# A change to a kernel

A Trainium2 kernel in raw Bass for eight cores. Each change is traced through the code before it is run; then its result is given, and at the end why.

## The inputs

From the reference program:

~~~python
D_MODEL = 1024
BATCH = 8
SEQ = 2048
DEPTH = 1
MEM_LEN = 256
RET_HEADS = 4
RET_DK = 256
RET_DV = 512
RET_CHUNK = 128
ROPE_BASE = 10000.0
DIFF_HEADS = 8
DIFF_D = 64
Q_BLOCK = 128
MEM_HEADS = 4
MEM_D = 256
D_FF = 2816
FFN_RES = 0.5
EPS = 1e-6
NEG = -1e30
N_BRANCH = 3
RET_QK_W = RET_HEADS * RET_DK
RET_V_W = RET_HEADS * RET_DV
DIFF_QK_W = DIFF_HEADS * 2 * DIFF_D
DIFF_V_W = DIFF_HEADS * 2 * DIFF_D
MEM_Q_W = MEM_HEADS * MEM_D
IN_SPLITS = (RET_QK_W, RET_QK_W, RET_V_W, RET_V_W, DIFF_QK_W, DIFF_QK_W, DIFF_V_W, MEM_Q_W, N_BRANCH * D_MODEL)
IN_WIDTH = sum(IN_SPLITS)
kernel_name = "hybrid_retention_diffattn_memory_macaron"
def setup_inputs(seed: int = 0) -> dict:
    key = jax.random.key(seed)
    ks = jax.random.split(key, 32)
    f32 = jnp.float32
    def normal(k, shape, scale):
        return jax.random.normal(k, shape, f32) * scale
    def gain(k, shape):
        return 1.0 + 0.02 * jax.random.normal(k, shape, f32)
    L = DEPTH
    start = jax.random.randint(ks[2], (BATCH, 1), 0, 1024)
    positions = (start + jnp.arange(SEQ)[None, :]).astype(jnp.int32)
    return {
        "x": normal(ks[0], (BATCH, SEQ, D_MODEL), 1.0),
        "mem": normal(ks[1], (BATCH, MEM_LEN, D_MODEL), 1.0),
        "positions": positions,
        "g_ffn1": gain(ks[3], (L, D_MODEL)),
        "w_ffn1_in": normal(ks[4], (L, D_MODEL, 2 * D_FF), D_MODEL ** -0.5),
        "w_ffn1_out": normal(ks[5], (L, D_FF, D_MODEL), D_FF ** -0.5),
        "g_mix": gain(ks[6], (L, D_MODEL)),
        "w_in": normal(ks[7], (L, D_MODEL, IN_WIDTH), D_MODEL ** -0.5),
        "g_diff_q": gain(ks[8], (L, DIFF_D)),
        "g_diff_k": gain(ks[9], (L, DIFF_D)),
        "lam_q1": normal(ks[10], (L, DIFF_D), 0.1),
        "lam_k1": normal(ks[11], (L, DIFF_D), 0.1),
        "lam_q2": normal(ks[12], (L, DIFF_D), 0.1),
        "lam_k2": normal(ks[13], (L, DIFF_D), 0.1),
        "g_diff_out": gain(ks[14], (L, 2 * DIFF_D)),
        "g_mem_q": gain(ks[15], (L, MEM_D)),
        "g_mem_k": gain(ks[16], (L, MEM_D)),
        "g_mem": gain(ks[17], (L, D_MODEL)),
        "w_mem_kv": normal(ks[18], (L, D_MODEL, 2 * MEM_Q_W), D_MODEL ** -0.5),
        "w_br_ret": normal(ks[19], (L, RET_V_W, D_MODEL), RET_V_W ** -0.5),
        "w_br_diff": normal(ks[20], (L, DIFF_V_W, D_MODEL), DIFF_V_W ** -0.5),
        "w_br_mem": normal(ks[21], (L, MEM_Q_W, D_MODEL), MEM_Q_W ** -0.5),
        "w_o": normal(ks[22], (L, D_MODEL, D_MODEL), D_MODEL ** -0.5),
        "g_ffn2": gain(ks[23], (L, D_MODEL)),
        "w_ffn2_in": normal(ks[24], (L, D_MODEL, 2 * D_FF), D_MODEL ** -0.5),
        "w_ffn2_out": normal(ks[25], (L, D_FF, D_MODEL), D_FF ** -0.5),
    }
~~~

## The kernel

This version passes the check below. Parts that the changes do not touch are left out, as marked.

~~~python
import math
from contextlib import ExitStack
import numpy as np
import ml_dtypes
import concourse.bass as bass
import concourse.mybir as mybir
from concourse.bass_utils import run_bass_kernel_spmd
F32 = mybir.dt.float32
BF16 = mybir.dt.bfloat16
I32 = mybir.dt.int32
AF = mybir.ActivationFunctionType
ALU = mybir.AluOpType
S = 2048
D = 1024
KC = 8
DFF = 2816
NT = 4
TT = 512
EPS = 1e-6
NCORES = 8
LAM_INIT = 0.8 - 0.6 * math.exp(0.0)
GAMMA = [1.0 - 2.0 ** (-5.0 - h) for h in range(4)]
# ... lines 23 to 27 left out
OFF_DQ, OFF_DK, OFF_DV, OFF_MQ, OFF_GT = 6144, 7168, 8192, 9216, 10240
# ... lines 29 to 31 left out
CB_ID, CB_O1024, CB_BD64, CB_O256, CB_ONE, CB_TRI, CB_N = 0, 128, 256, 384, 512, 640, 768
# ... lines 33 to 35 left out
    def __init__(self, name, rng=None, bank=False):
# ... lines 37 to 39 left out
        self.rng = rng
        self.bank = bank
        self.under = []
        self.claimed = rng is None
# ... lines 44 to 46 left out
class Op:
    __slots__ = ("eng", "fn", "reads", "writes", "cost", "lat", "sig", "fuse", "tab", "dma")
    def __init__(self, eng, fn, reads, writes, cost, lat=0.0, signal=True, fuse=True, tab=None, dma=None):
        self.eng, self.fn, self.reads, self.writes = eng, fn, reads, writes
        self.cost, self.lat, self.sig, self.fuse, self.tab, self.dma = cost, lat, signal, fuse, tab, dma
class Prog:
    SEM_LAT = 0.06
    def __init__(self, nc, es):
# ... lines 55 to 57 left out
        self.sems = [es.enter_context(nc.semaphore("s_" + n)) for n in ENG_NAMES]
        self.dma_sem_ids = {}
        for q in ("sp", "pool"):
            ids = []
            for i in range(NDMA_SEM):
                ids.append(len(self.sems))
                self.sems.append(es.enter_context(nc.semaphore(f"d_{q}{i}")))
# ... lines 65 to 75 left out
    def buf(self, name, rng=None, bank=False):
# ... lines 77 to 84 left out
    def _need(self, ename, tok):
# ... lines 86 to 91 left out
        assert val <= self.count[sid], f"wait for unsignalled token {tok} (count {self.count[sid]})"
        sn = self.snap.get(tok)
        if sn is not None:
            for i in range(self.nclk):
                if sn[i] > c[i]:
                    c[i] = sn[i]
        if c[sid] < val:
            c[sid] = val
        return True
    def _deps(self, ename, reads, writes):
# ... lines 102 to 107 stand in the diff
                deps.extend(t for t in b.readers if t[0] != me)
        for b in writes:
            if b.last_w is not None:
                deps.append(b.last_w)
            deps.extend(b.readers)
            if not b.claimed:
                for o in b.under:
                    if o.claimed:
                        if o.last_w is not None:
# ... lines 117 to 181 left out
        need = [tok for tok in deps if self._need(eng, tok)]
        fused = None
        if need and op.fuse and eng in ("act", "dve"):
# ... lines 185 to 224 left out
class Sched:
# ... lines 226 to 229 left out
        self.flags = set()
    def spawn(self, gen, prio):
        st = [prio, self.seq, gen, None]
        self.seq += 1
        self.live.append(st)
        self._step(st)
# ... lines 236 to 241 left out
    def run(self):
        P = self.P
# ... lines 244 to 270 left out
    def get(self):
        free = [i for i in self.ids if i not in self.held]
        i = free[0]
        self.held.add(i)
        self.ids.remove(i)
        self.ids.append(i)
        return i
    def put(self, i):
        self.held.discard(i)
# ... lines 280 to 282 left out
        self.plan, self.src, self.where = [], {}, {}
# ... lines 284 to 286 left out
    def add(self, tag, ap, n):
        self.plan.append(tag)
        self.src[tag] = (ap, n)
# ... lines 290 to 299 left out
    def take(self, tag):
        k = self.where[tag]
        return self.tiles[k], self.bufs[k]
    def give(self, tag):
        self.avail.append(self.where.pop(tag))
        self.pump()
def build_program():
    nc = bass.Bass("TRN2", target_bir_lowering=False)
    es = ExitStack()
    with es:
# ... lines 310 to 325 left out
        lamv_d = din("lamv", [1, 384])
# ... lines 327 to 330 left out
        P = Prog(nc, es)
        sch = Sched(P)
        flags = sch.flags
# ... lines 334 to 341 left out
        def fixed(name, n, dt):
            return alloc(es, name, [128, n], dt)[0]
        class Lay:
            def __init__(self, base):
                self.base = base
            def __enter__(self):
                self.st = ExitStack()
                self.st.__enter__()
                cursor[0] = region0[0]
                if self.base > region0[0]:
                    self.pad(self.base - region0[0])
                assert cursor[0] == self.base
                return self
            def __exit__(self, *a):
                self.st.__exit__(None, None, None)
                cursor[0] = self.base
                return False
            def pad(self, n):
                alloc(self.st, f"pad{len(P.ranged)}_{cursor[0]}", [128, n // 4], F32)
            def one(self, name, n, dt, parts=1):
                t, a = alloc(self.st, name, [128, n], dt)
                step = size_of([128, n], dt) // parts
                bs = [P.buf(f"{name}.{i}", (a + i * step, a + (i + 1) * step)) for i in range(parts)]
                return t, (bs[0] if parts == 1 else bs)
            def many(self, name, k, n, dt):
                both = [self.one(f"{name}{i}", n, dt) for i in range(k)]
                return [b[0] for b in both], [b[1] for b in both]
# ... lines 369 to 381 stand in the diff
        wts = [fixed(f"wbuf{i}", 4096, BF16) for i in range(4)]
        b_const = Buf("const")
        b_cbf = Buf("cbf")
        b_eps = Buf("eps")
        b_cret = Buf("cret")
        b_lam = Buf("lam")
        b_gdo = Buf("gdo")
# ... lines 389 to 391 left out
        dssb = [Buf(f"dss{i}") for i in range(4)]
        drcb = [Buf(f"drc{i}") for i in range(4)]
        hTb = [[Buf(f"hT{t}_{k}") for k in range(KC)] for t in range(NT)]
        W = Weights(P, wts, [Buf(f"wbuf{i}") for i in range(4)])
        nsq_s, nrs_s = Slots(range(2)), Slots(range(2))
        def hs(t, k):
            return hT[:, t * 4096 + k * 512:t * 4096 + (k + 1) * 512]
        def hcol(t, k, c):
            return hT[:, t * 4096 + k * 512 + c * 128:t * 4096 + k * 512 + (c + 1) * 128]
        base = cursor[0]
        region0[0] = base
        XB, YB = base, base + 66560
        SB = YB + 32768
        with Lay(XB) as L:
            xT, xTb = L.one("xT", NT * KC * TT, F32, NT * KC)
        with Lay(XB) as L:
            RT, RTb = L.one("RT", NT * 16 * TT, BF16, NT * 4)
        with Lay(XB) as L:
            MO, MOb = L.one("MO", NT * 8 * TT, BF16, NT)
# ... lines 411 to 416 stand in the diff
        with Lay(YB) as L:
            Y, Yb = L.one("Ysum", NT * 8 * TT, BF16, NT * 8)
        with Lay(YB) as L:
            cosT, cosb = L.one("cosT", S, F32, NT)
            sinT, sinb = L.one("sinT", S, F32, NT)
            qr, qrb, kr, krb, kT, kTb, sgt, sgtb = [], [], [], [], [], [], [], []
            for i in range(2):
                for lst, bl, nm, n, dt in ((qr, qrb, "qr", 1024, BF16), (kr, krb, "kr", 1024, BF16),
                                           (kT, kTb, "kT", 1024, BF16), (sgt, sgtb, "sgt", 512, F32)):
                    t_, b_ = L.one(f"{nm}{i}", n, dt)
# ... lines 427 to 437 left out
        with Lay(SB) as L:
            vR, vRb = [], []
            for i in range(2):
                t_, b_ = L.one(f"vR{i}", 4 * TT, BF16, 4)
# ... lines 442 to 444 left out
            for i in range(2):
                t_, b_ = L.one(f"sgR{i}", 4 * TT, BF16, 4)
# ... lines 447 to 453 left out
        with Lay(SB) as L:
# ... lines 455 to 459 left out
            gsb, gsbb = L.many("gsb", 2, TT, F32)
            mqn, mqnb = L.many("mqn", 2, 2 * TT, BF16)
            EM, EMb = L.many("EM", 4, TT, BF16)
        with Lay(SB) as L:
            dq, dqb, dk, dkb = [], [], [], []
            for i in range(2):
                t_, b_ = L.one(f"dq{i}", S, BF16, 4)
                dq.append(t_)
                dqb.append(b_)
                t_, b_ = L.one(f"dk{i}", S, BF16, 4)
                dk.append(t_)
                dkb.append(b_)
            qraw, qrawb = L.many("qraw", 2, TT, F32)
# ... lines 473 to 478 stand in the diff
                dO.append(t_)
                dOb.append(b_)
        pw = [es.enter_context(nc.psum_tensor(f"pw{i}", [128, 1024], F32)) for i in range(4)]
        bkb = [Buf(f"bank{i}", bank=True) for i in range(8)]
        banks_held = set()
        def bk(i):
            return pw[i // 2][:, (i % 2) * 512:(i % 2) * 512 + 512]
        def pool_of(*ids):
            return Slots(ids, banks_held)
        identb = cbf[:, CB_ID:CB_ID + 128]
        ones_d = cbf[:, CB_O1024:CB_O1024 + 128]
        bd64 = cbf[:, CB_BD64:CB_BD64 + 128]
        ones256 = cbf[:, CB_O256:CB_O256 + 128]
        ones1 = cbf[:, CB_ONE:CB_ONE + 128]
        tri = cbf[:, CB_TRI:CB_TRI + 128]
        def mm(out, lhsT, rhs, start, stop, reads, writes, n, sig=None, group=True):
            kw = {} if group else {"skip_group_check": True}
            return Op("pe", lambda e: e.matmul(out, lhsT=lhsT, rhs=rhs, start=start, stop=stop, **kw),
                      reads, writes, max(n, 140) / 2400.0 + 0.003, 0.17, signal=stop if sig is None else sig)
# ... lines 498 to 500 left out
        def act(out, in_, func, reads, writes, n, **kw):
            ptr = sum(not isinstance(kw.get(k, 0.0), (int, float)) for k in ("bias", "scale"))
            c = 0.10 + n / 1200.0 + 0.093 * ptr + (0.19 if "accum_out" in kw else 0.0)
            return Op("act", lambda e: e.activation(out=out, in_=in_, func=func, **kw), reads, writes, c, 0.08,
                      fuse=("accum_out" not in kw), tab=TABS.get(func))
        def stt(out, in0, scalar, in1, op0, op1, reads, writes, n, **kw):
            return Op("dve", lambda e: e.scalar_tensor_tensor(out=out, in0=in0, scalar=scalar, in1=in1, op0=op0, op1=op1,
                                                              **kw), reads, writes, 0.16 + n / 960.0,
                      fuse=("accum_out" not in kw))
        def tt(out, in0, in1, op, reads, writes, n, fast=False, eng="dve"):
            c = 0.16 + n / (1920.0 if fast else 960.0)
            if eng == "pool":
                c = 0.2 + n / 500.0
            return Op(eng, lambda e: e.tensor_tensor(out=out, in0=in0, in1=in1, op=op), reads, writes, c)
        def ts(out, in0, s1, s2, op0, op1, reads, writes, n, fast=False):
            c = 0.16 + n / (1920.0 if fast else 960.0)
            if op1 is None:
                return Op("dve", lambda e: e.tensor_scalar(out=out, in0=in0, scalar1=s1, scalar2=None, op0=op0),
                          reads, writes, c)
            return Op("dve", lambda e: e.tensor_scalar(out=out, in0=in0, scalar1=s1, scalar2=s2, op0=op0, op1=op1),
                      reads, writes, c)
        def cp(out, in_, reads, writes, n, fast=False):
            return Op("dve", lambda e: e.tensor_copy(out=out, in_=in_), reads, writes,
                      0.16 + n / (1920.0 if fast else 960.0))
        def spdma(out, in_, reads, writes, nbytes):
            return Op("sp", lambda e: e.dma_start(out=out, in_=in_), reads, writes, 0.35, dma=nbytes / 190e3)
        def flag(f):
            return lambda: f in flags
        def plan_ffn(tag, wa, wb):
            for b in range(11):
                W.add((tag, "a", b), wa[b], 4096)
                if b % 2 == 1 or b == 10:
                    W.add((tag, "b", b // 2), wb[b // 2][:, 0:(4096 if b < 10 else 2048)], 4096 if b < 10 else 2048)
        def win_blk(c0):
# ... lines 535 to 542 stand in the diff
        for h in range(4):
            W.add(("rqk", h), win_d[h], 4096)
            W.add(("rv", h), win_blk(OFF_RV + h * 512), 4096)
            W.add(("rg", h), win_blk(OFF_RG + h * 512), 4096)
        plan_merge("mr", wbr_d, 4, 0)
        for i in range(4):
            W.add(("mkv", i), wkv_d[i], 4096)
        for i in range(2):
            W.add(("mq", i), win_blk(OFF_MQ + i * 512), 4096)
# ... lines 552 to 559 stand in the diff
        plan_ffn("f2", w2a_d, w2b_d)
        def wv(t, k, n=512):
            return t[:, k * n:(k + 1) * n]
        ms_pool = pool_of(7)
        def norm(xap, xb, t, gcol, done):
# ... lines 565 to 587 left out
        def ffn(tag, xap, xb, after):
# ... lines 589 to 597 left out
            def add(o, t, c, last):
                yield stt(xap(t, c), bk(o), 0.5, xap(t, c), ALU.mult, ALU.add, [bkb[o], xb(t, c)], [xb(t, c)], TT)
                f_out.put(o)
                if last:
                    flags.add((tag, "xc", t, c))
            def outp(pb, t, us, keys):
                wt, wb = W.take((tag, "b", pb))
# ... lines 605 to 633 left out
            for b in range(11):
                wt, wb = W.take((tag, "a", b))
# ... lines 636 to 664 left out
        def x2(t, k):
            src, o = (x2l, t) if t < 2 else (x2h, t - 2)
# ... lines 667 to 670 left out
        def load_consts():
            yield Op("dve", lambda e: e.memset(epsc[:, :], EPS), [], [b_eps], 0.1)
            yield Op("dve", lambda e: e.memset(onec[:, :], 1.0), [], [b_eps], 0.1)
            for t in range(NT):
                parts = 4 if t == 0 else 2
                n = KC // parts
                for i in range(parts):
                    if t == 0 and i == 1:
                        yield spdma(cbf[:, :], cbf_d[:, :], [], [b_cbf], 200000)
                        yield spdma(pvec[:, :], pvec_d[:, :], [], [b_const], 32768)
                    sl = slice(i * n * TT, (i + 1) * n * TT)
                    yield spdma(xT[:, t * 4096 + i * n * TT:t * 4096 + (i + 1) * n * TT], x_d[t][:, sl], [],
                                [x1b(t, k) for k in range(i * n, i * n + n)], n << 18)
                sch.spawn(norm(lambda k, t=t: x1(t, k), lambda k, t=t: x1b(t, k), t, PV_GFFN1, ("f1", "h", t)), 3)
# ... lines 685 to 691 stand in the diff
                yield tt(lamt[:, :], lamv[:, i * 128:i * 128 + 64], lamv[:, i * 128 + 64:i * 128 + 128], ALU.mult,
                         [lamvb], [lamtb], 64)
                yield Op("dve", lambda e, i=i: e.reduce_sum(out=lcol[:, i:i + 1], in_=lamt[:, :],
                                                            axis=mybir.AxisListType.X), [lamtb], [b_lam], 0.2)
# ... lines 696 to 702 stand in the diff
                ang, ta, tb, kf = rp[0], rp[1], rp[2], rp[3]
                ki = kf[:, :].bitcast(I32)
                yield ts(ang[:, :], posi[:, :], pvec[:, PV_INV:PV_INV + 1], None, ALU.mult, None, [posb, b_const],
                         [rpb[0]], TT)
                for which, dst, db in ((0, sinT, sinb), (1, cosT, cosb)):
                    if which == 1:
                        yield ts(ang[:, :], ang[:, :], math.pi / 2.0, None, ALU.add, None, [rpb[0]], [rpb[0]], TT, True)
                    yield ts(ki, ang[:, :], 1.0 / TWO_PI, None, ALU.mult, None, [rpb[0]], [rpb[3]], TT, True)
                    yield stt(ta[:, :], ki, -CW1, ang[:, :], ALU.mult, ALU.add, [rpb[3], rpb[0]], [rpb[1]], TT)
# ... lines 712 to 816 left out
        def r_tail(o, u, h, t, pp, c):
# ... lines 818 to 831 left out
            pb = bk(b).bitcast(BF16)
# ... lines 833 to 840 left out
        def r_core():
            st_pool = pool_of(5, 6)
            for h in range(4):
                for t in range(NT):
# ... lines 845 to 852 left out
                    for c in range(4):
# ... lines 854 to 877 left out
                        if n < 15:
# ... lines 879 to 882 left out
                            for dc in range(2):
                                j = ((n + 1) % 2) * 2 + dc
                                yield act(stbf[j][:, :], bk(st[dc]), AF.Copy, [bkb[st[dc]]], [stbfb[j]], TT,
                                          scale=float(GAMMA[h] ** (128.0 * (n + 1 - 8))))
                        yield flag(("rg", u, c))
                        sch.spawn(r_tail(o, u, h, t, pp, c), 1)
                    if t == 3:
                        for b in st:
                            st_pool.put(b)
# ... lines 892 to 903 stand in the diff
                    yield tt(yap, bk(z), gsb[i][:, :], ALU.mult, [bkb[z], gsbb[i]], [yb], TT)
                    banks.put(z)
                else:
                    yield tt(gsb[i][:, :], bk(z), gsb[i][:, :], ALU.mult, [bkb[z], gsbb[i]], [gsbb[i]], TT)
                    banks.put(z)
                    yield tt(yap, yap, gsb[i][:, :], ALU.add, [yb, gsbb[i]], [yb], TT)
                gsb_s.put(i)
                flags.add((tag, t, c))
            cpb = 8 // nw
            for wi in range(nw):
                wt, wb = W.take((tag, "w", wi))
                gi = wi * 2 // nw
                gt, gb = W.take((tag, "g", gi))
                for t in range(NT):
                    if wi == 0 and wait is not None:
# ... lines 919 to 929 stand in the diff
                            o = k * cpb * 128 + cc * 128
# ... lines 931 to 936 stand in the diff
        mk_pool = pool_of(3, 4, 5, 6, 7)
        mqn_s, EM_s, rlm_s = Slots(range(2)), Slots(range(4)), Slots(range(1))
        def m_load():
            yield spdma(memT[:, :], mem_d[:, :], [], [memTb], 1 << 20)
            flags.add("memT")
        def m_kv():
# ... lines 943 to 945 left out
            for k in range(KC):
# ... lines 947 to 950 left out
                yield mm(bk(m)[:, c256], ones_d, nsq[i][:, c256], k == 0, k == KC - 1, [nsqb[i], b_cbf], [bkb[m]], 256,
                         sig=True)
# ... lines 953 to 963 left out
            for blk in range(2):
                wt, wb = W.take(("mkv", blk))
# ... lines 966 to 997 left out
            for vb in range(2):
                wt, wb = W.take(("mkv", 2 + vb))
# ... lines 1000 to 1064 left out
        def m_proj(banks):
            for t in range(NT):
                for hm in range(4):
                    wt, wb = W.take(("mq", hm // 2))
# ... lines 1069 to 1081 left out
        d_main = pool_of(6, 7)
        qraw_s, dn_s, dO_s = Slots(range(2)), Slots(range(2)), Slots(range(2))
        def d_qk(b, which, h, t):
            pp = h % 2
            yield qraw_s.free
            r = qraw_s.get()
            yield cp(qraw[r][:, :], bk(b), [bkb[b]], [qrawb[r]], TT)
            d_main.put(b)
            yield nsq_s.free
            i = nsq_s.get()
            yield tt(nsq[i][:, :], qraw[r][:, :], qraw[r][:, :], ALU.mult, [qrawb[r]], [nsqb[i]], TT, eng="pool")
            yield d_main.free
            m = d_main.get()
            yield mm(bk(m), bd64, nsq[i][:, :], True, True, [nsqb[i], b_cbf], [bkb[m]], TT)
            nsq_s.put(i)
            yield nrs_s.free
            j = nrs_s.get()
            yield act(nrs[j][:, :], bk(m), AF.Ln, [bkb[m], b_eps], [nrsb[j]], TT, bias=epsc[:, 0:1])
            d_main.put(m)
            yield act(nrs[j][:, :], nrs[j][:, :], AF.Exp, [nrsb[j]], [nrsb[j]], TT, scale=-0.5)
            dst, db, g = (dq[pp], dqb[pp], PV_GDQ) if which == 0 else (dk[pp], dkb[pp], PV_GDK)
            yield stt(dst[:, t * TT:(t + 1) * TT], qraw[r][:, :], pvec[:, g:g + 1], nrs[j][:, :], ALU.mult, ALU.mult,
                      [qrawb[r], nrsb[j], b_const], [db[t]], TT)
            nrs_s.put(j)
            qraw_s.put(r)
            flags.add(("dqk", h, t, which))
        def d_vev(b, g, c):
            v4 = Vd[g][:, :].rearrange("p (c h e) -> p c h e", c=16, h=4)
# ... lines 1110 to 1143 stand in the diff
            yield lambda: all(i not in banks_held for i in range(6))
            for i in range(6):
                banks_held.add(i)
            for n, (h, qt, p) in enumerate(pairs):
                pp, w = h % 2, n % 2
                if p == 0:
                    yield lambda: all(("dqk", h, t, c) in flags for t in range(qt // 2 + 1) for c in range(2))
                diag = p == qt
                for kk in range(2):
                    kt = 2 * p + kk
                    q0 = 128 if (diag and kk == 1) else 0
                    for m in range(2):
                        pr = slice(m * 64, (m + 1) * 64)
                        o = pw[w][:, m * 512 + kk * 256 + q0:m * 512 + kk * 256 + 256]
                        yield mm(o, dk[pp][pr, kt * 128:(kt + 1) * 128], dq[pp][pr, qt * 256 + q0:qt * 256 + 256], kk == 0,
                                 True, [dkb[pp][kt // 4], dqb[pp][qt // 2]], [bkb[2 * w + m]], (256 - q0) // 2,
                                 sig=(kk == 1 or diag), group=False)
                yield lambda: pv_done[0] >= n - 1
                s3 = pw[w][:, :].rearrange("p (m c q) -> p m c q", m=2, c=2)
                e3 = ET[w][:, :].rearrange("p (m c q) -> p m c q", m=2, c=2)
                rd = [bkb[2 * w], bkb[2 * w + 1]]
                if not diag:
                    yield act(ET[w][:, :], pw[w][:, :], AF.Exp, rd, [ETb[w]], 1024, scale=0.125)
                else:
                    yield act(e3[:, :, 0, :], s3[:, :, 0, :], AF.Exp, rd, [ETb[w]], 512, scale=0.125)
                    yield act(e3[:, :, 1, 128:256], s3[:, :, 1, 128:256], AF.Exp, rd, [ETb[w]], 256, scale=0.125)
                    t3 = tri.rearrange("p (o q) -> p o q", o=1).broadcast_to([128, 2, 128])
                    for kk in range(2):
                        blk = e3[:, :, kk, kk * 128:(kk + 1) * 128]
                        yield tt(blk, blk, t3, ALU.mult, [ETb[w], b_cbf], [ETb[w]], 256, True)
                s_done[0] = n + 1
        def d_out():
            tile = None
            for n, (h, qt, p) in enumerate(pairs):
                w = n % 2
                if p == 0:
                    yield lambda: o_free[0] >= h * 8 + qt
                    g, hl = h // 4, h % 4
                    v4 = Vd[g][:, :].rearrange("p (c h e) -> p c h e", c=16, h=4)
                yield lambda: s_done[0] > n
                e3 = ET[w][:, :].rearrange("p (m c q) -> p m c q", m=2, c=2)
                diag = p == qt
                for kk in range(2):
                    kt = 2 * p + kk
                    yield lambda: ("dv", g, kt) in flags
                    for q in range(2):
                        if diag and kk == 1 and q == 0:
                            continue
                        for m in range(2):
                            first = kt == 0 and m == 0
                            last = diag and kk == q
                            yield mm(bk(4 + q)[:, m * 129:(m + 1) * 129], e3[:, m, kk, q * 128:(q + 1) * 128],
                                     v4[:, kt, hl, 0:129], first, last, [ETb[w], Vdb[g]], [bkb[4 + q]], 129,
                                     sig=(m == 1), group=False)
                pv_done[0] = n + 1
                if diag:
                    if qt % 2 == 0:
                        yield dO_s.free
                        tile = dO_s.get()
                    sch.spawn(d_tail(h, qt, tile), 0)
                    if qt == 7:
# ... lines 1205 to 1242 stand in the diff
            pb = bk(b).bitcast(BF16)
# ... lines 1244 to 1251 stand in the diff
            def add(o, t, c):
                yield tt(x2(t, c), bk(o), x2(t, c), ALU.add, [bkb[o], x2b(t, c)], [x2b(t, c)], TT)
                banks.put(o)
                if c == 7:
                    sch.spawn(norm(lambda k: x2(t, k), lambda k: x2b(t, k), t, PV_GFFN2, ("f2", "h", t)), 2)
            for t in range(NT):
                for c in range(8):
                    wt, wb = W.take(("wo", c // 4))
                    yield banks.free
                    o = banks.get()
                    yield lambda: ("md", t, 7) in flags
                    for k in range(KC):
                        q = k * 512 + (c % 4) * 128
                        yield mm(bk(o), wt[:, q:q + 128], Y[:, (t * 8 + k) * TT:(t * 8 + k + 1) * TT], k == 0, k == KC - 1,
                                 [wb, Yb[t * 8 + k]], [bkb[o]], TT)
                    sch.spawn(add(o, t, c), 1)
# ... lines 1268 to 1273 stand in the diff
        outb = Buf("out")
        def after2(t):
            src = x2l if t < 2 else x2h
            for half in range(2):
                sl = slice(half * 2048, half * 2048 + 2048)
                o = (t % 2) * 4096 + half * 2048
                yield lambda: all(("f2", "xc", t, c) in flags for c in range(half * 4, half * 4 + 4))
                yield spdma(out_d[t][:, sl], src[:, o:o + 2048], [x2b(t, k) for k in range(half * 4, half * 4 + 4)],
                            [outb], 1 << 20)
        def main():
# ... lines 1284 to 1293 left out
            yield from merge("mm", lambda t, k: (MO[:, (t * 8 + k) * TT:(t * 8 + k + 1) * TT], MOb[t]), 8, 2, 2, g_banks,
                             lambda t: (lambda: all(("mo", t, hm) in flags for hm in range(4))))
            yield lambda: not banks_held
            sch.spawn(d_score(), 2)
            sch.spawn(d_out(), 1)
            yield from d_proj()
            yield lambda: all(("dif", t, h) in flags for t in range(4) for h in range(8))
            for i in range(6):
# ... lines 1302 to 1309 stand in the diff
            yield from ffn("f2", x2, x2b, after2)
        def m_first():
            yield flag(("rcore", 15))
            yield from m_load()
            yield lambda: ("mkv", 3) in W.where
            yield from m_kv()
            flags.add("mkv")
# ... lines 1317 to 1332 left out
def _consts():
    cret = np.zeros((128, 512), dtype=np.float32)
    idx = np.arange(128, dtype=np.float64)
    for h in range(4):
        g = GAMMA[h]
        keep = (idx[None, :] >= idx[:, None]).astype(np.float64)
        cret[:, h * 128:(h + 1) * 128] = keep * (g ** (-idx - 1.0))[:, None] / 16.0
    cbf = np.zeros((128, CB_N), dtype=np.float32)
    cbf[:, CB_ID:CB_ID + 128] = np.eye(128)
    cbf[:, CB_O1024:CB_O1024 + 128] = 1.0 / 1024.0
    cbf[0:64, CB_BD64:CB_BD64 + 64] = 1.0 / 64.0
    cbf[64:128, CB_BD64 + 64:CB_BD64 + 128] = 1.0 / 64.0
    cbf[:, CB_O256:CB_O256 + 128] = 1.0 / 256.0
    cbf[:, CB_ONE:CB_ONE + 128] = 1.0
    cbf[:, CB_TRI:CB_TRI + 128] = (idx[None, :] >= idx[:, None]).astype(np.float32)
    return cret, cbf.astype(ml_dtypes.bfloat16)
def _pvec(inp):
    pv = np.zeros((128, 64), dtype=np.float32)
    def fm(v):
        return np.ascontiguousarray(np.asarray(v, dtype=np.float32).reshape(-1, 128).T)
    pv[:, PV_GFFN1:PV_GFFN1 + 8] = fm(inp["g_ffn1"][0])
    pv[:, PV_GMIX:PV_GMIX + 8] = fm(inp["g_mix"][0])
    pv[:, PV_GFFN2:PV_GFFN2 + 8] = fm(inp["g_ffn2"][0])
    pv[:, PV_GMEM:PV_GMEM + 8] = fm(inp["g_mem"][0])
    pv[:, PV_GDQ] = np.tile(np.asarray(inp["g_diff_q"][0], dtype=np.float32), 2)
    pv[:, PV_GDK] = np.tile(np.asarray(inp["g_diff_k"][0], dtype=np.float32), 2)
    pv[:, PV_GMQ:PV_GMQ + 2] = fm(inp["g_mem_q"][0])
    pv[:, PV_GMK:PV_GMK + 2] = fm(inp["g_mem_k"][0])
    idx = np.arange(128, dtype=np.float64)
# ... lines 1362 to 1378 left out
def make_in_maps(inp, ncores=NCORES):
    cret, cbf = _consts()
    ffn_cols = [np.concatenate([_span(b * 256, 256), _span(DFF + b * 256, 256)]) for b in range(11)]
    half = [_span(i * 512, 512) for i in range(2)]
# ... lines 1383 to 1424 left out
    return np.stack(outs, axis=0)
~~~

## The check

Each version is built for the chip and then run in the instruction-level simulator with its race detector on. The run must end, and the outputs must be finite and agree with the reference within bounds. A version can fail by a data race, a semaphore race, a deadlock, NaN or inf, wrong values, a read of memory that it has not written, or a refusal by the build. The simulator fills memory that was never written with NaN and refuses most reads of bytes that still belong to an earlier tile.

## Change 1, to the kernel above

~~~diff
--- before.py
+++ after.py
@@ -102,6 +102,7 @@
         deps = []
         me = self.eid[ename]
         for b in reads:
+            assert b.claimed or b.rng is None, b.name
             if b.last_w is not None:
                 deps.append(b.last_w)
             if b.bank:
@@ -369,13 +370,13 @@
         pvec = fixed("pvec_sb", 64, F32)
         cbf = fixed("cbf_sb", CB_N, BF16)
         cret = fixed("cret_sb", 512, F32)
-        gdo = fixed("gdo_sb", 128, F32)
+        gdo = fixed("gdo_sb", 1, F32)
         epsc = fixed("epsc", 1, F32)
         onec = fixed("onec", 1, F32)
         lcol = fixed("lcol", 4, F32)
         ssq = fixed("ssq", 8, F32)
         dss = fixed("dss", 16, F32)
-        drc = fixed("drc", 16, F32)
+        drc = fixed("drc", 32, F32)
         nsq = [fixed(f"nsq{i}", TT, BF16) for i in range(2)]
         nrs = [fixed(f"nrs{i}", TT, F32) for i in range(2)]
         hT = fixed("hT", KC * S, BF16)
@@ -411,6 +412,9 @@
         with Lay(XB) as L:
             DIF, DIFb = L.one("DIF", NT * 8 * TT, BF16, NT * 8)
             Vd, Vdb = L.many("Vd", 2, 16 * 4 * 130, BF16)
+        with Lay(XB) as L:
+            L.pad(32768)
+            Gd, Gdb = L.one("Gd", 8 * TT, F32, 8)
         with Lay(XB) as L:
             x2h, x2hb = L.one("x2h", 2 * KC * TT, F32, 2 * KC)
             x2l, x2lb = L.one("x2l", 2 * KC * TT, F32, 2 * KC)
@@ -473,6 +477,11 @@
             dn, dnb = L.many("dn", 2, TT, BF16)
             L.pad(4096)
             ET, ETb = L.many("ET", 2, 1024, BF16)
+            dU, dUb = [], []
+            for i in range(2):
+                t_, b_ = L.one(f"dU{i}", 4 * 258, F32, 2)
+                dU.append(t_)
+                dUb.append(b_)
             dO, dOb = [], []
             for i in range(2):
                 t_, b_ = L.one(f"dO{i}", TT, F32, 4)
@@ -535,8 +544,8 @@
             return win_d[c0 // 512]
         def plan_merge(tag, wsrc, nw, gate):
             for i in range(2):
+                W.add((tag, "g", i), win_blk(OFF_GT + gate * 1024 + i * 512), 4096)
                 W.add((tag, "w", i * nw // 2), wsrc[i * nw // 2], 4096)
-                W.add((tag, "g", i), win_blk(OFF_GT + gate * 1024 + i * 512), 4096)
                 if nw == 4:
                     W.add((tag, "w", i * 2 + 1), wsrc[i * 2 + 1], 4096)
         plan_ffn("f1", w1a_d, w1b_d)
@@ -552,8 +561,8 @@
         plan_merge("mm", wbm_d, 2, 2)
         for g in range(2):
             W.add(("dv", g), win_blk(OFF_DV + g * 512), 4096)
+            W.add(("dk", g), win_blk(OFF_DK + g * 512), 4096)
             W.add(("dq", g), win_blk(OFF_DQ + g * 512), 4096)
-            W.add(("dk", g), win_blk(OFF_DK + g * 512), 4096)
         plan_merge("md", wbd_d, 2, 1)
         for i in range(2):
             W.add(("wo", i), wo_d[i], 4096)
@@ -685,7 +694,7 @@
             flags.add(("f1", "x0"))
             yield spdma(cret[:, :], cret_d[:, :], [], [b_cret], 262144)
             yield spdma(lamv[:, :], lamv_d[0:1, :].broadcast_to([128, 384]), [], [lamvb], 200000)
-            yield spdma(gdo[:, :], lamv_d[0:1, 256:384].broadcast_to([128, 128]), [], [b_gdo], 65536)
+            yield spdma(gdo[:, :], lamv_d[0:1, 256:384].rearrange("a p -> p a"), [], [b_gdo], 512)
             sch.spawn(prep(), 6)
         def prep():
             for i in range(2):
@@ -696,7 +705,7 @@
             yield act(lcol[:, 0:2], lcol[:, 0:2], AF.Exp, [b_lam], [b_lam], 2)
             yield tt(lcol[:, 2:3], lcol[:, 1:2], lcol[:, 0:1], ALU.subtract, [b_lam], [b_lam], 1)
             yield ts(lcol[:, 2:3], lcol[:, 2:3], -LAM_INIT, None, ALU.add, None, [b_lam], [b_lam], 1)
-            yield ts(gdo[:, :], gdo[:, :], 1.0 - LAM_INIT, None, ALU.mult, None, [b_gdo], [b_gdo], 128)
+            yield ts(gdo[:, :], gdo[:, :], 1.0 - LAM_INIT, None, ALU.mult, None, [b_gdo], [b_gdo], 1)
             for t in range(NT):
                 tsl = slice(t * TT, (t + 1) * TT)
                 yield spdma(posi[:, :], pos_d[0:1, tsl].broadcast_to([128, TT]), [], [posb], 262144)
@@ -892,12 +901,20 @@
                     yield lambda: all(("rt", u, c) in flags for c in range(4))
                     flags.add(("rcore", u))
         gsb_s = Slots(range(2))
-        def merge(tag, src, nk, nw, bi, banks, wait):
+        def gate_mm(g, gt, gb, t, c):
+            for k in range(KC):
+                o = k * 512 + (c % 4) * 128
+                yield mm(bk(g), gt[:, o:o + 128], hs(t, k), k == 0, k == KC - 1, [gb, hTb[t][k]], [bkb[g]], TT)
+        def merge(tag, src, nk, nw, bi, banks, wait, pre={}):
             def ev(z, g, t, c):
                 yield gsb_s.free
                 i = gsb_s.get()
-                yield act(gsb[i][:, :], bk(g), AF.Sigmoid, [bkb[g]], [gsbb[i]], TT)
-                banks.put(g)
+                if g is None:
+                    ap, b_ = pre[t, c]
+                    yield act(gsb[i][:, :], ap, AF.Sigmoid, [b_], [gsbb[i]], TT)
+                else:
+                    yield act(gsb[i][:, :], bk(g), AF.Sigmoid, [bkb[g]], [gsbb[i]], TT)
+                    banks.put(g)
                 yb = Yb[t * 8 + c]
                 yap = Y[:, (t * 8 + c) * TT:(t * 8 + c + 1) * TT]
                 if bi == 0:
@@ -919,11 +936,11 @@
                         yield wait(t)
                     for cc in range(cpb):
                         c = wi * cpb + cc
-                        yield banks.free
-                        g = banks.get()
-                        for k in range(KC):
-                            o = k * 512 + (c % 4) * 128
-                            yield mm(bk(g), gt[:, o:o + 128], hs(t, k), k == 0, k == KC - 1, [gb, hTb[t][k]], [bkb[g]], TT)
+                        g = None
+                        if (t, c) not in pre:
+                            yield banks.free
+                            g = banks.get()
+                            yield from gate_mm(g, gt, gb, t, c)
                         yield banks.free
                         z = banks.get()
                         for k in range(nk):
@@ -931,6 +948,7 @@
                             ap, b_ = src(t, k)
                             yield mm(bk(z), wt[:, o:o + 128], ap, k == 0, k == nk - 1, [wb, b_], [bkb[z]], TT)
                         sch.spawn(ev(z, g, t, c), 1)
+                flags.add((tag, "half", wi))
                 W.give((tag, "w", wi))
                 if wi * 2 % nw == nw - 2 or nw == 2:
                     W.give((tag, "g", gi))
@@ -1110,34 +1128,54 @@
             yield cp(v4[:, c, :, 0:128], bk(b).rearrange("p (h e) -> p h e", h=4), [bkb[b]], [Vdb[g]], TT)
             d_main.put(b)
             flags.add(("dv", g, c))
+        def d_v(g, first):
+            v4 = Vd[g][:, :].rearrange("p (c h e) -> p c h e", c=16, h=4)
+            yield Op("dve", lambda e, v4=v4: e.memset(v4[:, :, :, 128:130], 1.0), [], [Vdb[g]], 0.3)
+            for c in range(16):
+                if not first:
+                    yield lambda: s_done[0] >= 36 + c * 6
+                wt, wb = W.take(("dv", g))
+                yield d_main.free
+                b = d_main.get()
+                for k in range(KC):
+                    yield mm(bk(b), hcol(c // 4, k, c % 4), wv(wt, k), k == 0, k == KC - 1, [wb, hTb[c // 4][k]],
+                             [bkb[b]], TT)
+                sch.spawn(d_vev(b, g, c), 2)
+            W.give(("dv", g))
         def d_proj():
-            for g in range(2):
-                v4 = Vd[g][:, :].rearrange("p (c h e) -> p c h e", c=16, h=4)
-                yield Op("dve", lambda e, v4=v4: e.memset(v4[:, :, :, 128:130], 1.0), [], [Vdb[g]], 0.3)
-                wt, wb = W.take(("dv", g))
-                for c in range(16):
+            yield from d_v(0, True)
+            sch.spawn(d_v(1, False), 9)
+            for h in range(8):
+                g, hl = h // 4, h % 4
+                if h >= 2:
+                    yield flag(("datt", h - 2))
+                for i in range(8):
+                    t, which = i // 2, 1 - i % 2
+                    if h >= 1:
+                        yield lambda: s_done[0] >= (h - 1) * 36 + i * 4 - 4
+                    yield lambda: (("dq" if which == 0 else "dk"), g) in W.where
+                    wt, wb = W.take(("dq" if which == 0 else "dk", g))
                     yield d_main.free
                     b = d_main.get()
                     for k in range(KC):
-                        yield mm(bk(b), hcol(c // 4, k, c % 4), wv(wt, k), k == 0, k == KC - 1, [wb, hTb[c // 4][k]],
-                                 [bkb[b]], TT)
-                    sch.spawn(d_vev(b, g, c), 2)
-                W.give(("dv", g))
-                for hl in range(4):
-                    h = g * 4 + hl
-                    if h >= 2:
-                        yield flag(("datt", h - 2))
-                    for t in range(NT):
-                        for which in (1, 0):
-                            wt, wb = W.take(("dq" if which == 0 else "dk", g))
-                            yield d_main.free
-                            b = d_main.get()
-                            for k in range(KC):
-                                o = k * 512 + hl * 128
-                                yield mm(bk(b), wt[:, o:o + 128], hs(t, k), k == 0, k == KC - 1, [wb, hTb[t][k]], [bkb[b]], TT)
-                            sch.spawn(d_qk(b, which, h, t), 2)
-                W.give(("dq", g))
-                W.give(("dk", g))
+                        o = k * 512 + hl * 128
+                        yield mm(bk(b), wt[:, o:o + 128], hs(t, k), k == 0, k == KC - 1, [wb, hTb[t][k]], [bkb[b]], TT)
+                    sch.spawn(d_qk(b, which, h, t), 2)
+                if hl == 3:
+                    W.give(("dk", g))
+                    W.give(("dq", g))
+            yield lambda: s_done[0] >= 252
+            for i in range(8):
+                t, c = i // 2, i % 2
+                yield lambda: s_done[0] >= 254 + i * 4
+                gt, gb = W.take(("md", "g", 0))
+                yield d_main.free
+                b = d_main.get()
+                yield from gate_mm(b, gt, gb, t, c)
+                sch.spawn(d_gev(b, i), 2)
+        def d_gev(b, i):
+            yield cp(Gd[:, i * TT:(i + 1) * TT], bk(b), [bkb[b]], [Gdb[i]], TT)
+            d_main.put(b)
         pairs = [(h, qt, p) for h in range(8) for qt in range(8) for p in range(qt + 1)]
         s_done, pv_done, o_free = [0], [0], [0]
         def d_score():
@@ -1205,38 +1243,38 @@
                         flags.add(("datt", h))
         def d_tail(h, qt, tile):
             half = qt % 2
-            for q in range(2):
-                i = half * 2 + q
-                B = bk(4 + q)
-                r2 = drc[:, i * 4:i * 4 + 2]
-                rn = drc[:, i * 4 + 2:i * 4 + 3]
-                dcol = dO[tile][:, i * 128:(i + 1) * 128]
-                yield Op("dve", lambda e, r2=r2, B=B: e.reciprocal(out=r2, in_=B[:, 128:258:129]), [bkb[4 + q]], [drcb[i]], 0.2)
-                yield tt(rn, drc[:, i * 4 + 1:i * 4 + 2], lcol[:, 2:3], ALU.mult, [drcb[i], b_lam], [drcb[i]], 1)
-                yield ts(dcol, B[:, 0:128], drc[:, i * 4:i * 4 + 1], None, ALU.mult, None, [bkb[4 + q], drcb[i]],
-                         [dOb[tile][i]], 128)
-                yield stt(dcol, B[:, 129:257], rn, dcol, ALU.mult, ALU.add, [bkb[4 + q], drcb[i], dOb[tile][i]],
-                          [dOb[tile][i]], 128)
+            t = qt // 2
+            u = (h * 4 + t) % 4
+            raw = dU[u % 2]
+            rawb = dUb[u % 2]
+            r4 = raw[:, :].rearrange("p (i e) -> p i e", i=4)
+            p4 = pw[2][:, :].rearrange("p (i e) -> p i e", i=2)
+            yield cp(r4[:, half * 2:half * 2 + 2, :], p4[:, :, 0:258], [bkb[4], bkb[5]], [rawb[half]], 516)
             o_free[0] = h * 8 + qt + 1
-            sq = 4 * ((h * 4 + qt // 2) % 4)
-            sb_ = dssb[(h * 4 + qt // 2) % 4]
+            if half == 0:
+                return
+            cc, el = drc[:, u * 8:u * 8 + 4], drc[:, u * 8 + 4:u * 8 + 8]
+            l0, l1 = raw[:, 128:1032:258], raw[:, 257:1032:258]
+            s4 = dss[:, 4 * u:4 * u + 4]
+            sb_ = dssb[u]
+            yield Op("dve", lambda e: e.reciprocal(out=cc, in_=l1), rawb, [drcb[u]], 0.18)
+            yield stt(cc, l0, lcol[:, 2:3], cc, ALU.mult, ALU.mult, rawb + [drcb[u], b_lam], [drcb[u]], 4)
+            yield stt(el, l0, EPS, l0, ALU.mult, ALU.mult, rawb + [drcb[u]], [drcb[u]], 4)
             yield dn_s.free
             j = dn_s.get()
-            for q in range(2):
-                i = half * 2 + q
+            for i in range(4):
                 dcol = dO[tile][:, i * 128:(i + 1) * 128]
+                yield stt(dcol, r4[:, i, 129:257], cc[:, i:i + 1], r4[:, i, 0:128], ALU.mult, ALU.add,
+                          [rawb[i // 2], drcb[u]], [dOb[tile][i]], 170)
                 yield stt(dn[j][:, i * 128:(i + 1) * 128], dcol, 1.0, dcol, ALU.mult, ALU.mult, [dOb[tile][i]],
-                          [dnb[j], sb_], 160, accum_out=dss[:, sq + i:sq + i + 1])
-            if half == 0:
-                dn_s.put(j)
-                return
-            s4 = dss[:, sq:sq + 4]
-            yield act(s4, s4, AF.Ln, [sb_, b_eps], [sb_], 4, scale=1.0 / 128.0, bias=epsc[:, 0:1])
+                          [dnb[j], sb_], 200, accum_out=s4[:, i:i + 1])
+            yield stt(s4, s4, 1.0 / 128.0, el, ALU.mult, ALU.add, [sb_, drcb[u]], [sb_], 4)
+            yield act(s4, s4, AF.Ln, [sb_], [sb_], 4)
             yield act(s4, s4, AF.Exp, [sb_], [sb_], 4, scale=-0.5)
             for i in range(4):
                 dcol = dO[tile][:, i * 128:(i + 1) * 128]
-                yield stt(dn[j][:, i * 128:(i + 1) * 128], dcol, dss[:, sq + i:sq + i + 1], gdo[:, :], ALU.mult, ALU.mult,
-                          [dOb[tile][i], sb_, b_gdo], [dnb[j]], 128)
+                yield ts(dn[j][:, i * 128:(i + 1) * 128], dcol, s4[:, i:i + 1], None, ALU.mult, None,
+                         [dOb[tile][i], sb_], [dnb[j]], 128, True)
             dO_s.put(tile)
             yield d_main.free
             b = d_main.get()
@@ -1244,8 +1282,8 @@
             for i in range(4):
                 yield tp(pb[:, i * 128:(i + 1) * 128], dn[j][:, i * 128:(i + 1) * 128], [dnb[j]], [bkb[b]], i == 3)
             dn_s.put(j)
-            t = qt // 2
-            yield cp(DIF[:, (t * 8 + h) * TT:(t * 8 + h + 1) * TT], pb[:, 0:512], [bkb[b]], [DIFb[t * 8 + h]], TT)
+            yield ts(DIF[:, (t * 8 + h) * TT:(t * 8 + h + 1) * TT], pb[:, 0:512], gdo[:, 0:1], None, ALU.mult, None,
+                     [bkb[b], b_gdo], [DIFb[t * 8 + h]], TT)
             d_main.put(b)
             flags.add(("dif", t, h))
         def wo(banks):
@@ -1268,6 +1306,9 @@
             for i in range(2):
                 W.give(("wo", i))
         def x_back(t0):
+            if t0 == 0:
+                yield flag(("md", "half", 0))
+                yield lambda: all(("md", t, c) in flags for t in range(NT) for c in range(2))
             for t in (t0, t0 + 1):
                 yield spdma((x2l if t < 2 else x2h)[:, (t % 2) * 4096:(t % 2 + 1) * 4096], xs_d[t], [xsb[t]],
                             [x2b(t, k) for k in range(KC)], 1 << 21)
@@ -1302,8 +1343,9 @@
                 banks_held.discard(i)
             sch.spawn(x_back(0), 3)
             d_banks = pool_of(0, 1, 2, 3)
+            pre = {(i // 2, i % 2): (Gd[:, i * TT:(i + 1) * TT], Gdb[i]) for i in range(8)}
             yield from merge("md", lambda t, k: (DIF[:, (t * 8 + k) * TT:(t * 8 + k + 1) * TT], DIFb[t * 8 + k]), 8, 2, 1,
-                             d_banks, None)
+                             d_banks, None, pre)
             sch.spawn(x_back(2), 3)
             yield from wo(pool_of(4, 5, 6))
             yield lambda: all(i not in banks_held for i in range(7))
~~~

### Trace

1. Hunks in order.
- `_deps` gains an assert that a ranged buffer is claimed when read.
- `gdo` goes from 128 to 1 column, `drc` from 16 to 32.
- New `Gd` at XB+32768, 8·512 fp32 columns.
- New `dU0/dU1` in the attention layout, 4·258 fp32 columns each.
- Weight plan: gate before `w`, `dk` before `dq`.
- `gdo` load becomes a [128,1] column, scaled over 1 element.
- `gate_mm`, `merge(..., pre)` and the flag `(tag,"half",wi)`.
- `d_v`, a paced `d_proj`, and `d_gev` writing `Gd`.
- `d_tail` copies banks 4 and 5 into `dU` and normalises without a division by l0.
- The `DIF` copy multiplies by `gdo`.
- `x_back(0)` waits for two conditions; `md` passes `pre`.

2. Weight slots, four tiles. Does any take come before its load? The order is dv0, dk0, dq0, dv1, dk1, dq1, md g0, md w0. Giving dv0 admits dk1. Giving dk0 and dq0 after head 3 admits dq1 and md g0. Giving dv1, whose last trip opens at `s_done[0] >= 126`, admits md w0. `d_proj` waits for `W.where` on dk/dq, and g0 is taken at 254 or later. The order holds.

3. Pacing, as a possible deadlock. Head 1, i=0 needs s_done >= -4; head 1, i=7 needs 24; head 7, i=7 needs 240, below 252. `("datt", h-2)` comes when s_done is about (h-1)·36. Output head 4 starts at n=144 and needs dv1 chunks, whose gates end at 126. The last gate tile waits for 254+28=282, and there are 288 pairs. Each threshold can be reached without the work it gates.

4. Does `Gd` overwrite live data? DIF ends at XB+32768. Vd0 spans 32768 to 49408, and Vd1 49408 to 66048. Gd spans 32768 to 49152, inside Vd0. Vd0 serves heads 0 to 3, pairs 0 to 143; Gd is written after 254, and the score loop keeps `pv_done[0] >= n - 1`. Its first write meets `b.under`, which holds Vd0. No live reader remains.

5. `x2l` lies over Gd. `x_back(0)` waits for `("md","half",0)` and for `("md",t,c)` with c in 0,1. Those flags follow the sigmoid that reads `pre`, so the DMA collects that reader. The x2 reads in `wo` come half a merge later. The gate offset `(c % 4) * 128` for c=0,1 matches weight g0. This closes.

6. `d_tail` values. `raw[:,128:1032:258]` gives columns 128, 386, 644, 902; `257:1032:258` gives 257, 515, 773, 1031. Four each. cc = -lam·l0/l1, and the tile O0 + cc·O1 is l0 times the old difference. The statistic becomes mean square + EPS·l0², so the factor l0 cancels. After the transpose the partition is the feature, so `gdo[:,0:1]` applies the right gain. The copy reads two PSUM banks of `pw[2]` on VectorE, the only PSUM operand there; both banks are listed. `o_free` rises only after the copy is issued.

7. Reuse of `dU[u % 2]`: can tile u+2 be copied in before tile u is read? `dO_s` has two slots, and `put(tile)` follows all reads of `raw`. Tile u+2 needs a slot returned by u or u+1; the tails share priority 0 and start in order, so u returns first. `drc` reaches u·8+8 = 32 for u=3, which fits.

8. `gdo` DMA: 128 elements of 4 bytes, one per partition. It is small and slow, with no wrong address.

9. Space, since `dU` adds to the deepest printed layout. Fixed bytes per partition: pvec 256, cbf 1536, cret 2048, nsq 2048, nrs 4096, hT 32768, wbuf 4·8192=32768. These give 75520. The small ones, gdo 4, epsc 4, onec 4, lcol 16, ssq 32, dss 64, drc 128, give 252 before padding. So base is at least 75772.

10. Above base, SB = base + 66560 + 32768 = base + 99328. Attention layout: dq/dk 4·4096=16384, qraw 4096, dn 2048, pad 4096, ET 4096, dU 2·4128=8256, dO 4096. The sum is 43072. `Lay.__enter__` pads from region0 up to SB while the fixed tensors stay allocated, so the top is at least 75772+99328+43072 = 218172 bytes.

11. Against the limit: the Trainium skill (SBUF) gives 224 KiB active less a 16 KiB descriptor scratch, about 208 KiB = 212992 bytes. The new top exceeds it by 5180 bytes before any padding. Check on the passing version: gdo was 512 and drc 64, so base is 76216; 76216+99328+34816 = 210360, which fits with about 2,400 to spare. The change adds 8256 and saves 444. Do the pads or shared regions hide this? `L.pad(4096)` is kept ahead of ET, and dU is placed between ET and dO in the same open `Lay`, so nothing is reused. `nc = bass.Bass("TRN2", ...)` requests no smaller scratch in the printed lines. The body of `alloc` and lines 334 to 341 are left out; an extra allocation there could only raise the top.

12. Weighing. The traced schedule, ranges and arithmetic hold. The space overrun does not depend on schedule and would be met during allocation, before any instruction. The remaining doubt is whether the builder really holds back the full 16 KiB. The forecast is a refusal for lack of SBUF space.

Verdict before the run: the build refuses it (chance of passing: 35 in 100).

### Result

The version was refused by the build.

~~~text
AssertionError: ran out of SBUF while allocating tensor dU1 (dt.float32[128, 1032]); need 4128B, have 2784B (base=226560, top=229344)
  line 1459, in kernel: _NC_CACHE["nc"] = build_program()
  line 482, in build_program: t_, b_ = L.one(f"dU{i}", 4 * 258, F32, 2)
  line 363, in one: t, a = alloc(self.st, name, [128, n], dt)
  line 339, in alloc: t = st.enter_context(nc.sbuf_tensor(name, list(shape), dt))
~~~

## Trying a fix

Steps 10 and 11 found this overrun. `dU1` needs 4128 bytes and has 2784; `dO` behind it needs 4096 more, so 5440 are missing. Normalising inside `dU` makes `dO` redundant, and dropping the 4096-byte pad supplies the rest.

~~~diff
--- before.py
+++ after.py
@@ -476,5 +476,4 @@
             qraw, qrawb = L.many("qraw", 2, TT, F32)
             dn, dnb = L.many("dn", 2, TT, BF16)
-            L.pad(4096)
             ET, ETb = L.many("ET", 2, 1024, BF16)
             dU, dUb = [], []
@@ -483,9 +482,4 @@
                 dU.append(t_)
                 dUb.append(b_)
-            dO, dOb = [], []
-            for i in range(2):
-                t_, b_ = L.one(f"dO{i}", TT, F32, 4)
-                dO.append(t_)
-                dOb.append(b_)
         pw = [es.enter_context(nc.psum_tensor(f"pw{i}", [128, 1024], F32)) for i in range(4)]
         bkb = [Buf(f"bank{i}", bank=True) for i in range(8)]
@@ -1246,6 +1240,6 @@
             t = qt // 2
             u = (h * 4 + t) % 4
-            raw = dU[u % 2]
-            rawb = dUb[u % 2]
+            raw = dU[tile]
+            rawb = dUb[tile]
             r4 = raw[:, :].rearrange("p (i e) -> p i e", i=4)
             p4 = pw[2][:, :].rearrange("p (i e) -> p i e", i=2)
@@ -1264,8 +1258,8 @@
             j = dn_s.get()
             for i in range(4):
-                dcol = dO[tile][:, i * 128:(i + 1) * 128]
-                yield stt(dcol, r4[:, i, 129:257], cc[:, i:i + 1], r4[:, i, 0:128], ALU.mult, ALU.add,
-                          [rawb[i // 2], drcb[u]], [dOb[tile][i]], 170)
-                yield stt(dn[j][:, i * 128:(i + 1) * 128], dcol, 1.0, dcol, ALU.mult, ALU.mult, [dOb[tile][i]],
+                dcol = r4[:, i, 0:128]
+                yield stt(dcol, r4[:, i, 129:257], cc[:, i:i + 1], dcol, ALU.mult, ALU.add,
+                          [rawb[i // 2], drcb[u]], [rawb[i // 2]], 170)
+                yield stt(dn[j][:, i * 128:(i + 1) * 128], dcol, 1.0, dcol, ALU.mult, ALU.mult, [rawb[i // 2]],
                           [dnb[j], sb_], 200, accum_out=s4[:, i:i + 1])
             yield stt(s4, s4, 1.0 / 128.0, el, ALU.mult, ALU.add, [sb_, drcb[u]], [sb_], 4)
@@ -1273,7 +1267,7 @@
             yield act(s4, s4, AF.Exp, [sb_], [sb_], 4, scale=-0.5)
             for i in range(4):
-                dcol = dO[tile][:, i * 128:(i + 1) * 128]
+                dcol = r4[:, i, 0:128]
                 yield ts(dn[j][:, i * 128:(i + 1) * 128], dcol, s4[:, i:i + 1], None, ALU.mult, None,
-                         [dOb[tile][i], sb_], [dnb[j]], 128, True)
+                         [rawb[i // 2], sb_], [dnb[j]], 128, True)
             dO_s.put(tile)
             yield d_main.free
~~~

The layout shrinks by 8192 bytes, so its top falls to 226592 and leaves 2752 free. `dO_s` now holds each `dU` tile from its first copy to its last read. The in-place write leaves columns 128 to 257 alone. The new risk is `ET` sliding onto a range that the pad kept free, likely that of `gsb`; the merges end before the first `ET` write or start after the last read. A second, hidden fault remains possible. Chance of passing: 73 in 100.

The patched version passed the check.

The pass confirms that the layout fits with `dO` and the pad gone and `dU[tile]` normalised in place. It was not run on a chip. The patch cures the shortage and gives up the separate `dO` tiles and the pad's distance. Where `gsb` lies was a guess at left-out lines. In "leaves columns 128 to 257 alone" the columns are those of each 258-column group. A smaller pad of up to 2752 bytes would also fit; no hunk was tested alone.

## Why change 1 failed

The rule that decides the case is that tensors open together in one `Lay`, and the fixed ones below them, each need their own bytes under the top of SBUF. It follows from the allocator's message and from the `Lay` code, which pads up to `SB` and releases nothing before exit. Before the change the same pad and `dO` lines fitted, because the 8256 bytes of `dU` were not there.

On a chip. The build refuses this version, so no program exists and nothing reaches a chip.

The trace in hindsight. The forecast was right. Steps 9 to 11 decided it, and their sums recount correctly: 75520 + 252 fixed, 43072 for the layout, 218172 in all, 5180 over. The message leads to 5440 over, 260 more: 32 because its top, 229344, is 32 below 224 KiB, and 228 that the padding explains in part. Its base at `dU1` is 16612 above the trace's 209948, likely the 16 KiB scratch plus those 228 bytes, so the doubt in step 12 is in effect settled. Step 7, "so u returns first", rests on the left-out scheduler body and was not run here. The patched version indexes `dU` by `tile`, so the reuse of `dU` no longer depends on that order.

To carry over. When a change adds tiles to the deepest layout of a nearly full SBUF, add up the fixed tensors, the region offsets and the kept pads in bytes against 224 KiB less the 16 KiB scratch, before tracing the schedule.
